# Rebalancing of sparse expert rows and GELU steps against the routing phases, with earlier weight loads and moved ScalarE and TensorE steps

A Trainium2 kernel in raw Bass, reviewed for correctness before it was run.

## The reference

~~~python
import math
import jax, jax.numpy as jnp
from jax import lax
import numpy as np
D_MODEL = 2048
BATCH = 1
SEQ = 512
DEPTH = 1
N_MEM = 256
MEM_HEADS = 4
MEM_HEAD_DIM = 128
MEM_WIDTH = MEM_HEADS * MEM_HEAD_DIM
MLA_HEADS = 8
QK_NOPE = 128
QK_ROPE = 64
V_HEAD = 128
Q_LORA = 512
KV_LORA = 512
ROPE_THETA = 10000.0
MAX_POS_OFFSET = 4096
Q_BLOCK = 128
MLA_WIDTH = MLA_HEADS * V_HEAD
LRU_WIDTH = 1024
LRU_BLOCKS = 8
LRU_BLOCK_DIM = LRU_WIDTH // LRU_BLOCKS
CONV_WIDTH = 4
CONV_PAD_LEFT = 2
LRU_C = 8.0
MIX_WIDTH = MLA_WIDTH + LRU_WIDTH
SPLIT_CQ = Q_LORA
SPLIT_CKV = SPLIT_CQ + KV_LORA
SPLIT_KPE = SPLIT_CKV + QK_ROPE
SPLIT_LRUX = SPLIT_KPE + LRU_WIDTH
IN_WIDTH = SPLIT_LRUX + LRU_WIDTH
PEER_HEADS = 8
N_KEYS = 128
N_EXPERTS = N_KEYS * N_KEYS
PEER_QUERY = 256
PEER_HALF = PEER_QUERY // 2
PEER_TOPK = 16
TOKEN_BLOCK = 128
DN_ALPHA = (2.0 * DEPTH) ** 0.25
DN_BETA = (8.0 * DEPTH) ** -0.25
LN_EPS = 1e-5
RMS_EPS = 1e-6
kernel_name = "hybrid_mla_rglru_peer_encoder"
def layer_norm(x, g, b):
    xf = x.astype(jnp.float32)
    mu = jnp.mean(xf, axis=-1, keepdims=True)
    var = jnp.mean(jnp.square(xf - mu), axis=-1, keepdims=True)
    return ((xf - mu) * lax.rsqrt(var + LN_EPS)).astype(x.dtype) * g + b
def rms_norm(x, g):
    xf = x.astype(jnp.float32)
    return (xf * lax.rsqrt(jnp.mean(xf * xf, axis=-1, keepdims=True) + RMS_EPS)).astype(x.dtype) * g
def rope_tables(positions, dtype):
    inv_freq = ROPE_THETA ** (-jnp.arange(0, QK_ROPE, 2, dtype=jnp.float32) / QK_ROPE)
    ang = positions.astype(jnp.float32)[..., None] * inv_freq
    return jnp.cos(ang).astype(dtype), jnp.sin(ang).astype(dtype)
def apply_rope(t, cos, sin):
    t1, t2 = jnp.split(t, 2, axis=-1)
    return jnp.concatenate([t1 * cos - t2 * sin, t2 * cos + t1 * sin], axis=-1)
def mla_attention(c_q, c_kv, k_pe, cos, sin, q_norm_g, w_uq, kv_norm_g, w_ukv):
    B, S, _ = c_q.shape
    q = (rms_norm(c_q, q_norm_g) @ w_uq).reshape(B, S, MLA_HEADS, QK_NOPE + QK_ROPE)
    q_nope = q[..., :QK_NOPE]
    q_pe = apply_rope(q[..., QK_NOPE:], cos[:, :, None, :], sin[:, :, None, :])
    kv = (rms_norm(c_kv, kv_norm_g) @ w_ukv).reshape(B, S, MLA_HEADS, QK_NOPE + V_HEAD)
    k_nope = kv[..., :QK_NOPE]
    v = kv[..., QK_NOPE:]
    k_rot = apply_rope(k_pe, cos, sin)
    scale = (QK_NOPE + QK_ROPE) ** -0.5
    nb = S // Q_BLOCK
    def to_blocks(t):
        return t.reshape(B, nb, Q_BLOCK, *t.shape[2:]).swapaxes(0, 1)
    def attend(blk):
        qn, qp = blk
        s = (jnp.einsum('bqhd,bkhd->bhqk', qn, k_nope)
             + jnp.einsum('bqhr,bkr->bhqk', qp, k_rot))
        p = jax.nn.softmax(s.astype(jnp.float32) * scale, axis=-1).astype(v.dtype)
        return jnp.einsum('bhqk,bkhd->bqhd', p, v)
    o = lax.map(attend, (to_blocks(q_nope), to_blocks(q_pe)))
    return o.swapaxes(0, 1).reshape(B, S, MLA_WIDTH)
def centred_depthwise_conv(x, w, b):
    S = x.shape[1]
    xp = jnp.pad(x, ((0, 0), (CONV_PAD_LEFT, CONV_WIDTH - 1 - CONV_PAD_LEFT), (0, 0)))
    out = b + xp[:, 0:S] * w[0]
    for k in range(1, CONV_WIDTH):
        out = out + xp[:, k:k + S] * w[k]
    return out
def rg_lru(xc, wa, ba, wx, bx, lam, reverse):
    B, S, _ = xc.shape
    xb = xc.reshape(B, S, LRU_BLOCKS, LRU_BLOCK_DIM)
    r = jax.nn.sigmoid(jnp.einsum('bsni,nij->bsnj', xb, wa).reshape(B, S, LRU_WIDTH) + ba)
    i = jax.nn.sigmoid(jnp.einsum('bsni,nij->bsnj', xb, wx).reshape(B, S, LRU_WIDTH) + bx)
    log_a = -LRU_C * r.astype(jnp.float32) * jax.nn.softplus(-lam.astype(jnp.float32))
    a = jnp.exp(log_a)
    b_in = jnp.sqrt(-jnp.expm1(2.0 * log_a)) * (i * xc).astype(jnp.float32)
    def combine(e1, e2):
        a1, b1 = e1
        a2, b2 = e2
        return a1 * a2, a2 * b1 + b2
    _, h = lax.associative_scan(combine, (a, b_in), axis=1, reverse=reverse)
    return h.astype(xc.dtype)
def memory_cross_attention(x, mem, wq, wk, wv, wo):
    B, S, _ = x.shape
    M = mem.shape[1]
    q = (x @ wq).reshape(B, S, MEM_HEADS, MEM_HEAD_DIM)
    k = (mem @ wk).reshape(B, M, MEM_HEADS, MEM_HEAD_DIM)
    v = (mem @ wv).reshape(B, M, MEM_HEADS, MEM_HEAD_DIM)
    s = jnp.einsum('bshd,bmhd->bhsm', q, k).astype(jnp.float32) * (MEM_HEAD_DIM ** -0.5)
    p = jax.nn.softmax(s, axis=-1).astype(v.dtype)
    o = jnp.einsum('bhsm,bmhd->bshd', p, v).reshape(B, S, MEM_WIDTH)
    return o @ wo
def peer_ffn(x, w_pq, sub_keys1, sub_keys2, peer_u, peer_v):
    B, S, D = x.shape
    T = B * S
    xt = x.reshape(T, D)
    q = (xt @ w_pq).reshape(T, PEER_HEADS, PEER_QUERY)
    s1 = jnp.einsum('thd,nd->thn', q[..., :PEER_HALF], sub_keys1).astype(jnp.float32)
    s2 = jnp.einsum('thd,nd->thn', q[..., PEER_HALF:], sub_keys2).astype(jnp.float32)
    v1, i1 = lax.top_k(s1, PEER_TOPK)
    v2, i2 = lax.top_k(s2, PEER_TOPK)
    cand_s = (v1[..., :, None] + v2[..., None, :]).reshape(T, PEER_HEADS, PEER_TOPK * PEER_TOPK)
    cand_i = (i1[..., :, None] * N_KEYS + i2[..., None, :]).reshape(T, PEER_HEADS, PEER_TOPK * PEER_TOPK)
    top_s, pos = lax.top_k(cand_s, PEER_TOPK)
    idx = jnp.take_along_axis(cand_i, pos, axis=-1)
    gate = jax.nn.softmax(top_s, axis=-1).astype(x.dtype)
    nb = T // TOKEN_BLOCK
    def experts(blk):
        xb, ib, gb = blk
        u_sel = jnp.take(peer_u, ib, axis=0)
        act = jax.nn.gelu(jnp.einsum('thkd,td->thk', u_sel, xb), approximate=False) * gb
        v_sel = jnp.take(peer_v, ib, axis=0)
        return jnp.einsum('thk,thkd->td', act, v_sel)
    out = lax.map(experts, (xt.reshape(nb, TOKEN_BLOCK, D),
                            idx.reshape(nb, TOKEN_BLOCK, PEER_HEADS, PEER_TOPK),
                            gate.reshape(nb, TOKEN_BLOCK, PEER_HEADS, PEER_TOPK)))
    return out.reshape(B, S, D)
def setup_inputs(seed: int = 0) -> dict:
    key = jax.random.key(seed)
    ks = iter(jax.random.split(key, 48))
    def nrm(shape, scale):
        return jax.random.normal(next(ks), shape, jnp.float32) * scale
    def gain(shape):
        return 1.0 + nrm(shape, 0.02)
    L = DEPTH
    x = nrm((BATCH, SEQ, D_MODEL), 1.0)
    mem = nrm((BATCH, N_MEM, D_MODEL), 1.0)
    offsets = jax.random.randint(next(ks), (BATCH, 1), 0, MAX_POS_OFFSET, dtype=jnp.int32)
    positions = offsets + jnp.arange(SEQ, dtype=jnp.int32)[None, :]
    in_ln_g = gain((D_MODEL,))
    in_ln_b = nrm((D_MODEL,), 0.02)
    w_in = nrm((L, D_MODEL, IN_WIDTH), D_MODEL ** -0.5)
    q_norm_g = gain((L, Q_LORA))
    w_uq = nrm((L, Q_LORA, MLA_HEADS * (QK_NOPE + QK_ROPE)), Q_LORA ** -0.5)
    kv_norm_g = gain((L, KV_LORA))
    w_ukv = nrm((L, KV_LORA, MLA_HEADS * (QK_NOPE + V_HEAD)), KV_LORA ** -0.5)
    conv_w = nrm((L, CONV_WIDTH, LRU_WIDTH), CONV_WIDTH ** -0.5)
    conv_b = nrm((L, LRU_WIDTH), 0.02)
    lru_wa = nrm((L, 2, LRU_BLOCKS, LRU_BLOCK_DIM, LRU_BLOCK_DIM), LRU_BLOCK_DIM ** -0.5)
    lru_ba = nrm((L, 2, LRU_WIDTH), 0.02)
    lru_wx = nrm((L, 2, LRU_BLOCKS, LRU_BLOCK_DIM, LRU_BLOCK_DIM), LRU_BLOCK_DIM ** -0.5)
    lru_bx = nrm((L, 2, LRU_WIDTH), 0.02)
    a0 = jax.random.uniform(next(ks), (L, 2, LRU_WIDTH), jnp.float32, 0.9, 0.999)
    s0 = a0 ** (1.0 / LRU_C)
    lru_lambda = jnp.log(s0) - jnp.log1p(-s0)
    attn_out_g = gain((L, MLA_WIDTH))
    lru_out_g = gain((L, LRU_WIDTH))
    w_out = nrm((L, MIX_WIDTH, D_MODEL), DN_BETA * MIX_WIDTH ** -0.5)
    ln1_g = gain((L, D_MODEL))
    ln1_b = nrm((L, D_MODEL), 0.02)
    w_mq = nrm((L, D_MODEL, MEM_WIDTH), D_MODEL ** -0.5)
    w_mk = nrm((L, D_MODEL, MEM_WIDTH), D_MODEL ** -0.5)
    w_mv = nrm((L, D_MODEL, MEM_WIDTH), D_MODEL ** -0.5)
    w_mo = nrm((L, MEM_WIDTH, D_MODEL), DN_BETA * MEM_WIDTH ** -0.5)
    ln2_g = gain((L, D_MODEL))
    ln2_b = nrm((L, D_MODEL), 0.02)
    w_pq = nrm((L, D_MODEL, PEER_HEADS * PEER_QUERY), D_MODEL ** -0.5)
    sub_keys1 = nrm((L, N_KEYS, PEER_HALF), PEER_HALF ** -0.5)
    sub_keys2 = nrm((L, N_KEYS, PEER_HALF), PEER_HALF ** -0.5)
    peer_u = nrm((L, N_EXPERTS, D_MODEL), D_MODEL ** -0.5)
    peer_v = nrm((L, N_EXPERTS, D_MODEL), DN_BETA)
    ln3_g = gain((L, D_MODEL))
    ln3_b = nrm((L, D_MODEL), 0.02)
    return {
        "x": x, "mem": mem, "positions": positions,
        "in_ln_g": in_ln_g, "in_ln_b": in_ln_b,
        "w_in": w_in, "q_norm_g": q_norm_g, "w_uq": w_uq, "kv_norm_g": kv_norm_g, "w_ukv": w_ukv,
        "conv_w": conv_w, "conv_b": conv_b,
        "lru_wa": lru_wa, "lru_ba": lru_ba, "lru_wx": lru_wx, "lru_bx": lru_bx, "lru_lambda": lru_lambda,
        "attn_out_g": attn_out_g, "lru_out_g": lru_out_g, "w_out": w_out,
        "ln1_g": ln1_g, "ln1_b": ln1_b,
        "w_mq": w_mq, "w_mk": w_mk, "w_mv": w_mv, "w_mo": w_mo,
        "ln2_g": ln2_g, "ln2_b": ln2_b,
        "w_pq": w_pq, "sub_keys1": sub_keys1, "sub_keys2": sub_keys2,
        "peer_u": peer_u, "peer_v": peer_v,
        "ln3_g": ln3_g, "ln3_b": ln3_b,
    }
def reference(x, mem, positions, in_ln_g, in_ln_b, w_in, q_norm_g, w_uq, kv_norm_g, w_ukv,
              conv_w, conv_b, lru_wa, lru_ba, lru_wx, lru_bx, lru_lambda,
              attn_out_g, lru_out_g, w_out, ln1_g, ln1_b,
              w_mq, w_mk, w_mv, w_mo, ln2_g, ln2_b,
              w_pq, sub_keys1, sub_keys2, peer_u, peer_v, ln3_g, ln3_b):
    cos, sin = rope_tables(positions, x.dtype)
    x = layer_norm(x, in_ln_g, in_ln_b)
    for l in range(DEPTH):
        h = x @ w_in[l]
        c_q = h[..., :SPLIT_CQ]
        c_kv = h[..., SPLIT_CQ:SPLIT_CKV]
        k_pe = h[..., SPLIT_CKV:SPLIT_KPE]
        lru_x = h[..., SPLIT_KPE:SPLIT_LRUX]
        lru_gate = h[..., SPLIT_LRUX:]
        y_attn = mla_attention(c_q, c_kv, k_pe, cos, sin, q_norm_g[l], w_uq[l], kv_norm_g[l], w_ukv[l])
        xc = centred_depthwise_conv(lru_x, conv_w[l], conv_b[l])
        h_fwd = rg_lru(xc, lru_wa[l, 0], lru_ba[l, 0], lru_wx[l, 0], lru_bx[l, 0], lru_lambda[l, 0], False)
        h_bwd = rg_lru(xc, lru_wa[l, 1], lru_ba[l, 1], lru_wx[l, 1], lru_bx[l, 1], lru_lambda[l, 1], True)
        y_lru = (h_fwd + h_bwd) * jax.nn.gelu(lru_gate)
        y_mix = jnp.concatenate([rms_norm(y_attn, attn_out_g[l]), rms_norm(y_lru, lru_out_g[l])], axis=-1)
        x = layer_norm(DN_ALPHA * x + y_mix @ w_out[l], ln1_g[l], ln1_b[l])
        y_mem = memory_cross_attention(x, mem, w_mq[l], w_mk[l], w_mv[l], w_mo[l])
        x = layer_norm(DN_ALPHA * x + y_mem, ln2_g[l], ln2_b[l])
        y_ffn = peer_ffn(x, w_pq[l], sub_keys1[l], sub_keys2[l], peer_u[l], peer_v[l])
        x = layer_norm(DN_ALPHA * x + y_ffn, ln3_g[l], ln3_b[l])
    return x
_drawn_inputs = setup_inputs
def setup_inputs(seed=0):
    import zlib
    import numpy as np
    out = dict(_drawn_inputs(seed))
    spreads = {}
    factors = {'q_norm_g': 2.681,
     'lru_ba': 5.804,
     'lru_bx': 4.269,
     'attn_out_g': 2.675,
     'ln3_g': 8.077,
     'ln3_b': 8.147,
     'lru_out_g': 3.074}
    for name, (base, spread) in spreads.items():
        noise = np.random.default_rng([zlib.crc32(name.encode()), seed]).standard_normal(out[name].shape)
        drawn = base * np.exp(spread * noise) if base else spread * noise
        out[name] = __import__('jax').numpy.asarray(drawn.astype(out[name].dtype))
    for name, factor in factors.items():
        out[name] = (out[name] * factor).astype(out[name].dtype)
    return out
~~~

## The kernel before

This version passed the check below.

Parts that the change does not touch are left out, as marked.

~~~python
import math
from contextlib import ExitStack
import numpy as np
import concourse.bass as bass
from concourse import mybir
F32 = mybir.dt.float32
I32 = mybir.dt.int32
U32 = mybir.dt.uint32
ALU = mybir.AluOpType
ACT = mybir.ActivationFunctionType
AX = mybir.AxisListType.X
P = 128
D = 2048
S = 512
NB = S // P
KT = D // P
MEM = 256
MH = 4
HEADS = 8
NOPE = 128
ROPE = 64
LORA = 512
LW = 1024
NL = LW // P
PH = 8
NK = 128
TOPK = 16
HK = PH * TOPK
HALVES = 2 * PH
CQ, CKV, KPE, LRUX = 512, 1024, 1088, 2112
ALPHA = 2.0 ** 0.25
LN_EPS = 1e-5
RMS_EPS = 1e-6
ATT_SCALE = (NOPE + ROPE) ** -0.5
MEM_SCALE = 128.0 ** -0.5
TW = 1024
NW = 8
BANK = 512
ARENA = 53184
C_CONVW, C_CONVB, C_BA, C_BX, C_LAM, C_QG, C_KVG, C_AG, C_LG, C_FREQ, C_SIGN = 0, 32, 40, 56, 72, 88, 92, 96, 104, 112, 113
NCOL = 114
TWO_PI_A = 6.28125
TWO_PI_B = float(np.float32(round((2 * math.pi - TWO_PI_A) * 2 ** 20) / 2 ** 20))
TWO_PI_C = float(2 * math.pi - TWO_PI_A - TWO_PI_B)
ROUND = 12582912.0
SCORE_BANKS = [4, 5, 2, 3]
QUAD = [0, 1, 2, 3]
DB = 2
DT = DB * P
ET = 4
CH = 2 * TOPK
HC = 2
TG = 32
PW = 2 * TW
SLOTS = 4
TILES = [40, 32, 32, 24]
FIRST = [sum(TILES[:g]) for g in range(4)]
GCAP = max(TILES)
PQ_AFTER = [2, 5, 8, 11]
TURN_AFTER = 17
ONEHOT_FROM = 19
RSTEPS = 2 * HK // 4
HALVES_BEFORE = 37
ROWS_BEFORE = HALVES_BEFORE // 2 + 1
POSITIONS = sum(TILES) - TILES[0] + sum(TILES)
def half_pos(k):
    return 3 + (k - HALVES_BEFORE) * (POSITIONS - 6) // (2 * RSTEPS - HALVES_BEFORE)
ROUTE_POS = {8: 2, 15: 3}
W_UNITS = ([f"mix0.{h}.{c}" for h in range(2) for c in QUAD] + ["mix2.0", "b0.q", "mix2.1"]
           + [f"b0.wo{c}" for c in QUAD] + ["mix2.2", "b0.pq0", "mix2.3", "b0.pq1"] + [f"mix31.{c}" for c in QUAD]
           + ["b0.pq2", "d.q", "b0.pq3"] + [f"d.wo{c}" for c in QUAD] + ["b1.q", "d.pq0"]
           + [f"b1.wo{c}" for c in QUAD] + ["d.pq1", "d.pq2", "d.pq3"])
for _t in range(TILES[0]):
    W_UNITS.append(f"U0.{_t}")
    if _t in PQ_AFTER:
        W_UNITS.append(f"b1.pq{PQ_AFTER.index(_t)}")
for _g in range(4):
    W_UNITS += [f"V{_g}.{c}.{l}" for c in QUAD for l in range(TILES[_g] // ET)]
    if _g < 3:
        W_UNITS += [f"U{_g + 1}.{t}" for t in range(TILES[_g + 1])]
def weigh_pos(q):
    if q < TILES[0] // 8:
        return (0, 1, 2, 3, 5)[q]
    g = max(k for k in range(4) if FIRST[k] // 8 <= q)
    i = q - FIRST[g] // 8
    start = sum(TILES[:g]) + sum(TILES[1:g])
    return start + 12 + 8 * i if 8 * i + 8 < TILES[g] else start + TILES[g] + 1
GATES_AFTER = {q: 2 * sum(1 for k in range(2 * RSTEPS) if half_pos(k) < weigh_pos(q - 2)) + 5 for q in range(5, NK // 8)}
def pairs_of(unit):
    if unit[:4] == "mix0":
        return 2
    return 1 if unit[0] in "UV" or ".wo" in unit else 4
W_AT, _n = {}, 0
for _u in W_UNITS:
    _n += pairs_of(_u)
    W_AT[_u] = _n
PE_STEPS = ([f"b0.x1T{q}" for q in QUAD] + ["b0.qT", "b0.sc", "b0.pT", "b0.pv"] + [f"b0.x2T{q}" for q in QUAD]
            + ["b0.pqT0", "b0.key0", "b0.pqT1", "b0.key1", "b0.pqT2", "b0.key2"]
            + [f"d.x1T{g}" for g in range(8)] + ["d.sc0", "d.sc1", "b0.pqT3", "b0.key3", "d.pT0", "d.pT1", "d.pv"]
            + [f"b1.x1T{q}" for q in QUAD] + ["b1.qT", "b1.sc"] + [f"d.x2T{g}" for g in range(8)]
            + ["d.key0.0", "d.key0.1", "b1.pT", "b1.pv", "d.key1.0", "d.key1.1", "d.key2.0", "d.key2.1"]
            + [f"b1.x2T{q}" for q in QUAD] + ["d.key3.0", "d.key3.1"]
            + [f"b1.{n}{c}" for c in QUAD for n in ("pqT", "key")])
PE_AT = {n: k + 1 for k, n in enumerate(PE_STEPS)}
ACT_STEPS = ([f"b0.x1T{q}" for q in QUAD] + ["b0.q", "b0.qT", "b0.exp", "b0.pT", "b0.pv"]
             + [f"b0.x2T{q}" for q in QUAD] + ["b0.pq0", "b0.pqT0", "b0.key0", "b0.pq1", "b0.pqT1", "b0.key1",
                                               "b0.pq2", "b0.pqT2", "b0.key2"]
             + [f"d.x1T{g}" for g in range(8)] + ["d.q", "d.exp0", "d.exp1", "b0.pq3", "b0.pqT3", "b0.key3",
                                                  "d.pT0", "d.pT1", "d.pv"]
             + [f"b1.x1T{q}" for q in QUAD] + ["b1.q", "b1.qT", "b1.exp"] + [f"d.x2T{g}" for g in range(8)]
             + ["d.pq0", "d.key0.0", "d.key0.1", "b1.pT", "b1.pv", "d.pq1", "d.key1.0", "d.key1.1",
                "d.pq2", "d.key2.0", "d.key2.1"] + [f"b1.x2T{q}" for q in QUAD]
             + ["d.pq3", "d.key3.0", "d.key3.1"] + [f"b1.{n}{c}" for c in QUAD for n in ("pq", "pqT", "key")])
ACT_AT = {n: k + 1 for k, n in enumerate(ACT_STEPS)}
DVE_STEPS = ([f"mix0.{c}" for c in QUAD] + ["ln1_0", "mix2.0", "b0.max", "b0.prob", "mix2.1"]
             + [f"b0.wo{c}" for c in QUAD] + ["b0.x2", "mix2.2", "mix2.3", "ln1_2"]
             + [f"mix{b}.{c}" for c in QUAD for b in (3, 1)] + ["ln1_3", "ln1_1", "d.max0", "d.max1", "d.prob0", "d.prob1"]
             + [f"d.wo{c}.{tb}" for c in QUAD for tb in range(DB)] + ["d.x2_0", "d.x2_1", "b1.max", "b1.prob"]
             + [f"b1.wo{c}" for c in QUAD] + ["b1.x2"])
DVE_AT = {n: k + 1 for k, n in enumerate(DVE_STEPS)}
V1_FROM = 13
GELU_AT = [16 * k for k in range(1, 4)]
U2_FROM = 2 * HALVES_BEFORE + 6
V2_FROM = 2 * HALVES_BEFORE + 30
def buffer_turns(starts):
    last, turns = {}, []
    for r in range(4 * RSTEPS):
        open_now = [e for e in range(len(starts)) if starts[e] <= r]
        e = min(open_now, key=lambda k: last.get(k, -1))
        turns.append((e, last.get(e)))
        last[e] = r
    return turns
U_TURNS = buffer_turns([0, 0, U2_FROM])
V_TURNS = buffer_turns([0, V1_FROM, V2_FROM])
def fills(turns, r):
    return sum(1 for k in range(r + 1) if turns[k][0] == turns[r][0])
def chunk_of(j):
    return j // 8 if j < RSTEPS // 2 else 12 + (j - RSTEPS // 2) // 8
class InOrder:
    def __init__(self, eng, sem):
# ... lines 141 to 154 left out
def build(nc, x, memT, pos, cols_d, w_once, w_mix, w_row, w_feat, wq_pairs, lru_w, keysT, gains, peer_u, peer_v,
          peer_ut, peer_vt, gates_d, out):
    N_ONCE = w_once.shape[0]
    with ExitStack() as ctx:
        def sem(name):
            return ctx.enter_context(nc.semaphore(name))
        base = nc.sbuf_base
        arena = ctx.enter_context(nc.sbuf_tensor("arena", [P, ARENA], F32))
        at0 = [0]
        def place(name, cols, at=None, dt=F32):
            at = at0[0] if at is None else at
            at0[0] = at + cols
            assert at + cols <= ARENA, (name, at + cols)
            v = arena[:, at:at + cols]
            return v if dt == F32 else v.bitcast(dt)
        X = place("X", NB * D, 0)
        A = place("A", KT * S, 8192)
        KN, V = A[:, 0:4096], A[:, 4096:8192]
        Y = place("Y", KT * S, 16384)
        MEMT = Y[:, 0:KT * MEM]
        W = place("W", NW * TW, 24576)
        W2 = [W[:, s * PW:(s + 1) * PW] for s in range(SLOTS)]
        KM = place("KM", MH * MEM, 32768)
        VM = place("VM", 2 * 512, 33792)
        C = place("C", 8 * S, 34816)
        GAIN_G, GAIN_B = C[:, 0:D], C[:, D:2 * D]
        SC, SC2, MISC = 38912, 43008, 51712
        at0[0] = SC
        COS, SINS, KR = (place(n, S) for n in ("cos", "sins", "kr"))
        RS = place("rs", S)
        SQ = [place(f"sq{e}", S) for e in range(2)]
        TMP, TMP2 = place("tmp", S), place("tmp2", S)
        assert at0[0] == SC2
        LX = [place(f"lx{e}", S + 4) for e in range(2)]
        XC1 = [place(f"xc{e}", S) for e in range(2)]
        LWT = [place(f"lw{e}", 4 * P) for e in range(2)]
        R_ = [place(f"r{d}", S) for d in range(2)]
        I_ = [place(f"i{d}", S) for d in range(2)]
        D_ = [place(f"d{d}", S) for d in range(2)]
        H_ = [place(f"h{d}", S) for d in range(2)]
        at0[0] = SC2
        WQ = place("wq", 1536)
        at0[0] += 512
        QN = [place(f"qn{e}", S) for e in range(2)]
        QR = place("qr", S)
        PM = [place(f"pm{e}", S) for e in range(4)]
        PT = place("pt", 4 * S)
        VH = [place(f"vh{e}", 4 * P) for e in range(2)]
        assert at0[0] == MISC
        UB = [place("u0", D, 8192), place("u1", D, 10240), place("u2", D, SC2)]
        VB = [place("v0", D, 12288), place("v1", D, 22528), place("v2", D, SC2 + 2 * D)]
        ACC = place("acc", D, 14336)
        ACC1 = X[:, 0:D]
        XTD = place("xT dense", DB * D, 16384)
        SCR1 = place("dense scratch", 2048, 20480)
        QTD, OTD = SCR1[:, 0:1024], SCR1[:, 1024:2048]
        QF = [SCR1[:, e * 1024:(e + 1) * 1024] for e in range(2)]
        OH = [SCR1[:, e * 1024:(e + 1) * 1024] for e in range(2)]
        G = place("g", GCAP * DT, 32768)
        XT = place("xT", D, SC)
        PR, PRT = place("pr", 1024), place("prT", 1024)
        QB = [PR[:, e * 512:(e + 1) * 512] for e in range(2)]
        QT, OT = PRT[:, 0:512], PRT[:, 512:1024]
# ... lines 218 to 220 left out
        DPR, DPRT = place("dense probs", 2048, SC2), place("dense probs T", 2048)
        WS = place("gate staging", NK * TG, SC2)
        WD = [SCR1, place("gates of tiles", 2048, SC2 + D)]
        SKR = place("key scores", 4 * 512)
        SK = [SKR[:, e * 512:(e + 1) * 512] for e in range(4)]
        CAND = place("cand", CH * TOPK)
        EQ = CAND
        TV = place("top values", 2 * CH)
        TI = place("top index", 2 * CH, dt=U32)
        TIF = place("top index as float", 2 * CH)
        CP = place("chosen places", CH, dt=U32)
        CA = place("first part", CH, dt=U32)
        CB = place("second part", CH, dt=U32)
        CAF, CBF = place("caf", CH), place("cbf", CH)
        S1, S2 = place("s1", CH), place("s2", CH)
        CV, GATE = place("chosen sums", HK), place("gate", HK)
        IDX = place("idx", DB * HK, dt=I32)
# ... lines 238 to 241 left out
        IDENT = place("ident", P)
        ONES = place("ones", P)
        IOTA = place("iota", NK)
        C4 = place("c4", 16)
        SM = place("small", 256)
        DOT = [place(f"dot{e}", 4) for e in range(2)]
        GEL = [place(f"gel{e}", 4) for e in range(2)]
        AV = [place(f"act{e}", 4) for e in range(2)]
        TB = arena[:, at0[0]:at0[0] + 3 * DT]
        assert at0[0] + 3 * DT <= ARENA
        COLS = place("cols", NCOL)
        KEYS = place("keys", 2 * NK)
        STATS, MV, RSTD, NEWTON = SM[:, 0:24], SM[:, 24:26], SM[:, 26:27], SM[:, 27:28]
        GS, GR = SM[:, 48:50], SM[:, 56:58]
        STATS3 = [SM[:, 112 + 24 * e:136 + 24 * e] for e in range(2)]
        MV3, RSTD3, NEWTON3 = SM[:, 200:204], SM[:, 204:206], SM[:, 206:208]
        LM = [SM[:, 64 + 16 * k:80 + 16 * k] for k in range(6)]
        MX, NMX, RSUM, RINV = ([SM[:, 64 + 16 * u + 4 * k:68 + 16 * u + 4 * k] for u in range(3)] for k in range(4))
# ... lines 260 to 263 left out
        ps = ctx.enter_context(nc.psum_tensor("ps", [P, 8, BANK], F32))
        def bank(k, n=BANK):
            return ps[:, k, 0:n]
        def two_banks(k):
            return ps[:, k:k + 2, :].rearrange("p a n -> p (a n)")
        def col(k):
            return COLS[:, k:k + 1]
        def xrow(b):
            return X[:, b * D:(b + 1) * D]
        consts_set = sem("consts_set")
        consts2_set = sem("consts2_set")
        cols_in = sem("cols_in")
        keys_in = sem("keys_in")
        x_in = [sem(f"x_in{b}") for b in range(NB)]
        mem_in = [sem(f"mem_in{e}") for e in range(2)]
        pos_in = sem("pos_in")
        gain0_in, gain1_in, gain2_in, gain3_in = (sem(f"gain{k}_in") for k in range(4))
        w_full = [sem(f"w_full{s}") for s in range(NW)]
        w_used = sem("w_used")
        mem_ev = sem("mem_ev")
        ln0_done = sem("ln0_done")
# ... lines 285 to 315 left out
        pool_tick = sem("pool_tick")
        dve_done, dve_tick, act_tick = sem("dve_done"), sem("dve_tick"), sem("act_tick")
        block = ctx.enter_context(nc.Block())
        @block.sync
        def _(sp):
            half = KT * MEM // 2
            sp.dma_start(MEMT[:, 0:half], memT[:, 0:half]).then_inc(mem_in[0], 16)
            sp.dma_start(W[:, 0:TW], w_once[0]).then_inc(w_full[0], 16)
            sp.dma_start(MEMT[:, half:2 * half], memT[:, half:2 * half]).then_inc(mem_in[1], 16)
            sp.dma_start(COLS, cols_d).then_inc(cols_in, 16)
            for s in range(1, NW):
                sp.dma_start(W[:, s * TW:(s + 1) * TW], w_once[s]).then_inc(w_full[s], 16)
            for b in range(NB):
                sp.dma_start(X[:, b * D:(b + 1) * D], x[b * P:(b + 1) * P, :]).then_inc(x_in[b], 16)
                if b == 0:
                    sp.dma_start(GAIN_G, gains[0:1, :].partition_broadcast(P)).then_inc(gain0_in, 16)
                    sp.dma_start(GAIN_B, gains[1:2, :].partition_broadcast(P)).then_inc(gain0_in, 16)
            sp.dma_start(KEYS, keysT).then_inc(keys_in, 16)
            sp.dma_start(TMP.bitcast(I32), pos.partition_broadcast(P)).then_inc(pos_in, 16)
            with sp.Fori(1, N_ONCE // NW) as i:
                for s in range(NW):
                    sp.wait_ge(w_used, i * NW + (s - NW + 1))
                    sp.dma_start(W[:, s * TW:(s + 1) * TW],
                                 w_once[bass.ds(i * NW + s, 1), :, :].rearrange("t p n -> p (t n)")
                                 ).then_inc(w_full[s], 16)
            done = N_ONCE // NW * NW
            for t in range(done, N_ONCE):
                sp.wait_ge(w_used, t - NW + 1)
                sp.dma_start(W[:, (t - done) * TW:(t - done + 1) * TW], w_once[t]).then_inc(w_full[t - done], 16)
            at = [0]
            def pair(src, unit):
                n = at[0]
                s = (n + 1) % SLOTS
                if n < SLOTS:
                    sp.wait_ge(w_used, N_ONCE - 2 * SLOTS + 2 + 2 * n)
                else:
                    sp.wait_ge(wb_used, n - SLOTS + 1)
                sp.dma_start(W2[s], src).then_inc(wb_full[s], 16)
# ... lines 354 to 358 left out
            MQ, MO, PQ = 0, 4, 8
# ... lines 360 to 376 left out
            for c in QUAD:
                pairs(w_row, MO + c, 1, f"d.wo{c}")
            pairs(w_row, MQ, 4, "b1.q")
            pairs(w_feat, 4, 4, "d.pq0")
            for c in QUAD:
                pairs(w_row, MO + c, 1, f"b1.wo{c}")
            for c in (1, 2, 3):
                pairs(w_feat, 4 + 4 * c, 4, f"d.pq{c}")
# ... lines 385 to 393 left out
            def beside(p):
# ... lines 395 to 408 left out
                for g in range(4):
                    if p == start + 2 * TILES[g] + SLOTS and g == 2:
                        sp.wait_ge(wb_used, W_AT[f"V2.3.{TILES[2] // ET - 1}"])
                        sp.dma_start(GAIN3_G, gains[6:7, :].partition_broadcast(P)).then_inc(gain3_in, 16)
                        sp.dma_start(GAIN3_B, gains[7:8, :].partition_broadcast(P)).then_inc(gain3_in, 16)
                    start += 2 * TILES[g]
            p = 0
# ... lines 416 to 439 left out
        def _(pool):
# ... lines 441 to 470 left out
            pool.wait_ge(qn_mm, HEADS)
            pool.dma_start(GAIN_G, gains[4:5, :].partition_broadcast(P)).then_inc(gain2_in, 16)
            pool.dma_start(GAIN_B, gains[5:6, :].partition_broadcast(P)).then_inc(gain2_in, 16)
            pool.wait_ge(pv_mm, HEADS + 2)
            pool.dma_start(GAIN1_G, gains[2:3, :].partition_broadcast(P)).then_inc(gain1_in, 16)
            pool.dma_start(GAIN1_B, gains[3:4, :].partition_broadcast(P)).then_inc(gain1_in, 16)
            def load_gates(q):
                pool.wait_ge(g_ready, q - 1)
# ... lines 479 to 512 left out
        def _(pe):
            def tile_wait(t, ahead=0):
                pe.wait_ge(w_full[t % NW], ahead * (16 // NW) + 16 * (t // NW + 1))
            def tile(t):
                return W[:, (t % NW) * TW:(t % NW + 1) * TW]
# ... lines 518 to 520 left out
            for h in range(MH):
                for half in range(2):
# ... lines 523 to 525 left out
                    for k in range(8):
                        kt = half * 8 + k
                        last = pe.matmul(bank(h, MEM), tile(t)[:, k * P:(k + 1) * P], MEMT[:, kt * MEM:(kt + 1) * MEM],
                                         start=(kt == 0), stop=(kt == KT - 1))
                    last.then_inc(w_used, 1)
                    t += 1
            for j in range(8):
                tile_wait(t)
                for m in range(2):
                    for k in range(2):
                        kt = 2 * j + k
                        last = pe.matmul(bank(4 + m), MEMT[:, kt * MEM + m * P:kt * MEM + (m + 1) * P],
                                         tile(t)[:, k * 512:(k + 1) * 512], start=(kt == 0), stop=(kt == KT - 1))
                last.then_inc(w_used, 1)
                t += 1
            pe.wait_ge(consts2_set, 1)
            for b in range(NB):
                pe.wait_ge(ln0_done, b + 1)
                for q in range(4):
# ... lines 545 to 551 left out
                    last.then_inc(x0T_mm, 1)
            pe.wait_ge(x0T_ev, 4 * NB)
            pe.wait_ge(mem_ev, 6)
            def from_x0(out_ap, t, ahead):
                for half in range(2):
                    tile_wait(t + half, ahead)
                    for k in range(8):
                        kt = half * 8 + k
                        last = pe.matmul(out_ap, tile(t + half)[:, k * P:(k + 1) * P], A[:, kt * S:(kt + 1) * S],
                                         start=(kt == 0), stop=(kt == KT - 1))
                    last.then_inc(w_used, 1)
            with pe.Fori(0, NL // 2) as i:
                for e in range(2):
                    pe.wait_ge(xbank_free, i * 2 + (e + 1))
# ... lines 566 to 577 left out
            pe.wait_ge(gbank_free, NL + 2)
            def sum_over_features(n, b):
                pe.wait_ge(rms_sum, n)
                pe.matmul(bank(b), ONES, TMP2, start=True, stop=True).then_inc(rms_mm, 1)
            for j in range(8):
                if j == 4:
                    sum_over_features(1, 0)
                    pe.wait_ge(rbank_free, NL + 1)
                if j == 6:
                    pe.wait_ge(l2_ev, 3)
                    sum_over_features(2, 2)
                from_x0(bank(j), t, 0)
                t += 2
            pe.wait_ge(l2_ev, 2)
            from_x0(bank(1), t, 0)
            t += 2
            pe.wait_ge(l2_ev, 8)
            sum_over_features(3, 3)
            pe.wait_ge(rms_done, 2)
            for hh in range(HEADS // 2):
                if hh >= 2:
                    pe.wait_ge(kv_ev, 2 * hh - 2)
                tile_wait(t)
                for e in range(2):
                    for k in range(4):
                        last = pe.matmul(bank(4 + (2 * hh + e) % 4), tile(t)[:, e * 512 + k * P:e * 512 + (k + 1) * P],
                                         C[:, k * S:(k + 1) * S], start=(k == 0), stop=(k == 3))
                last.then_inc(w_used, 1)
                t += 1
            pe.wait_ge(rms_done, 3)
            pe.wait_ge(kr_done, 1)
            for half in range(2):
                if half:
                    pe.wait_ge(kv_ev, 12)
                for j in range(2):
                    tile_wait(t)
                    for b in range(NB):
                        for k in range(2):
                            kt = 2 * j + k
                            last = pe.matmul(bank(b), C[:, kt * S + b * P:kt * S + (b + 1) * P],
                                             tile(t)[:, k * 512:(k + 1) * 512], start=(kt == 0), stop=(kt == 3))
                    last.then_inc(w_used, 1)
                    t += 1
            pe.wait_ge(kv_ev, 16)
            with pe.Fori(0, HEADS // 2) as hp:
                pe.wait_ge(wq_full, hp * 16 + 16)
                pe.wait_ge(qr_done, hp + 1)
# ... lines 625 to 749 left out
            def b_keys(b, c):
# ... lines 751 to 754 left out
                did(last, f"b{b}.key{c}")
            def d_turned(name, told_by):
                for g in range(8):
                    if g % 4 == 0:
# ... lines 759 to 934 left out
        def _(act):
# ... lines 936 to 947 left out
            for h in range(MH):
                act.wait_ge(w_used, 2 * (h + 1))
                evict(KM[:, h * MEM:(h + 1) * MEM], bank(h, MEM)).then_inc(mem_ev, 1)
            act.wait_ge(w_used, 16)
            for m in range(2):
                evict(VM[:, m * 512:(m + 1) * 512], bank(4 + m)).then_inc(mem_ev, 1)
# ... lines 954 to 962 left out
            with act.Fori(0, NL // 2) as i:
                for e in range(2):
                    act.wait_ge(w_used, i * 8 + (16 + 2 * e + 2))
                    act.wait_ge(conv_done, i * 2 + (e + 1))
                    evict(LX[e][:, 2:2 + S], bank(e)).then_inc(xbank_free, 1)
                for e in range(2):
                    act.wait_ge(w_used, i * 8 + (20 + 2 * e + 2))
                    tick()
                    act.activation(Y[:, bass.ds(i * 1024 + (8 + e) * S, S)], bank(2 + e), ACT.Gelu
# ... lines 972 to 997 left out
            for j in range(8):
                act.wait_ge(w_used, 48 + 2 * j + 2)
                evict(C[:, j * S:(j + 1) * S], bank(j)).then_inc(l2_ev, 1)
                if j == 1:
# ... lines 1002 to 1008 left out
            for hh in range(HEADS // 2):
                act.wait_ge(w_used, 66 + hh + 1)
                for h in (2 * hh, 2 * hh + 1):
                    evict(KN[:, h * S:(h + 1) * S], bank(4 + h % 4)).then_inc(kv_ev, 1)
            for half in range(2):
                act.wait_ge(w_used, 70 + 2 * half + 2)
                for b in range(NB):
                    evict(V[:, b * 1024 + half * 512:b * 1024 + (half + 1) * 512], bank(b)).then_inc(kv_ev, 1)
            with act.Fori(0, HEADS // 2) as hp:
                for e in range(2):
                    act.wait_ge(qn_mm, hp * 2 + (e + 1))
                    evict(QN[e], bank(e)).then_inc(qn_ev, 1)
                def exp(n):
                    act.wait_ge(nmx_done, hp * 8 + (n + 1))
                    act.wait_ge(t_mm, hp * 8 + (n + 1))
# ... lines 1024 to 1090 left out
            def keys(b, c):
                to_ring(c if b == 0 else 12 + c, 7, f"b{b}.key{c}")
            def d_turned(name):
                for g in range(8):
                    product(f"d.{name}{g}")
# ... lines 1096 to 1100 left out
            def d_keys(c, tb):
                to_ring(4 + 2 * c + tb, 4 + (c % 2) * 2 + tb, f"d.key{c}.{tb}")
            def gate_exps(n):
                c = (n - 4) // 2 if 4 <= n < 12 else n % 4
                act.wait_ge(top_done, n + 1)
                act.activation(GATE[:, c * CH:(c + 1) * CH], GATE[:, c * CH:(c + 1) * CH], ACT.Exp).then_inc(gate_exp, 1)
            steps = [0]
            def gelu_rows():
                j = steps[0]
                steps[0] += 1
# ... lines 1111 to 1127 left out
            queries(0)
            exps("b0.max", PR, 6, 0, "b0.exp")
            memory(0)
            turned(0, "x2T")
            pq(0, 0)
            pq_turned(0, 0)
            keys(0, 0)
            act.activation(ACC, xrow(0), ACT.Copy, scale=ALPHA).then_inc(acc_ready, 1)
            pq(0, 1)
            pq_turned(0, 1)
            keys(0, 1)
            gate_exps(0)
            gelu_rows()
            gate_exps(1)
            gelu_rows()
            gelu_rows()
            pq(0, 2)
            pq_turned(0, 2)
            keys(0, 2)
            d_turned("x1T")
            gelu_rows()
            product("d.q")
            did(evict(QTD, two_banks(4)), "d.q")
            gate_exps(2)
            for tb in range(DB):
                exps(f"d.max{tb}", DPR[:, tb * 1024:(tb + 1) * 1024], 2 * tb, 1 + tb, f"d.exp{tb}")
            pq(0, 3)
            pq_turned(0, 3)
            keys(0, 3)
            for tb in range(DB):
                product(f"d.pT{tb}")
                did(evict(DPRT.rearrange("p (n t) -> p n t", n=8)[:, :, tb * P:(tb + 1) * P],
                          two_banks(2 * tb).rearrange("p (n t) -> p n t", n=8)), f"d.pT{tb}")
            product("d.pv")
            did(evict(OTD, two_banks(4)), "d.pv")
            gate_exps(3)
            gelu_rows()
            queries(1)
            exps("b1.max", PR, 6, 0, "b1.exp")
            d_turned("x2T")
            gelu_rows()
            d_pq(0)
            d_keys(0, 0)
            d_keys(0, 1)
            gelu_rows()
            memory(1)
            gate_exps(4)
            gelu_rows()
            d_pq(1)
            d_keys(1, 0)
            d_keys(1, 1)
            gate_exps(5)
            d_pq(2)
            gelu_rows()
            d_keys(2, 0)
            d_keys(2, 1)
            turned(1, "x2T")
            gate_exps(6)
            gelu_rows()
            d_pq(3)
            d_keys(3, 0)
            d_keys(3, 1)
            for t in range(0, ONEHOT_FROM - 3, 2):
                if t == 6:
                    gate_exps(9)
                gelu_dense(0, t)
                if t == 0:
                    gate_exps(7)
                    gelu_rows()
                    pq(1, 0)
                if t == 2:
                    pq_turned(1, 0)
                    gate_exps(8)
                    keys(1, 0)
                if t == 4:
                    gelu_rows()
                    pq(1, 1)
                    pq_turned(1, 1)
                if t == 6:
                    keys(1, 1)
                    gelu_rows()
                    pq(1, 2)
                if t == 8:
                    pq_turned(1, 2)
                    gate_exps(10)
                    keys(1, 2)
                    gelu_rows()
                if t == 10:
                    pq(1, 3)
                    pq_turned(1, 3)
                    gate_exps(11)
                if t == 12:
                    keys(1, 3)
                    gelu_rows()
            act.wait_ge(tb_mm, 1)
            turn = two_banks(4)
            evict(TB, turn[:, 0:3 * DT]).then_inc(tb_ev, 1)
            t = ONEHOT_FROM // 2 * 2 - 2
            for n in range(DT // 4):
                if n % 8 == 1:
                    gelu_dense(0, t)
                    t += 2
                if n in GELU_AT:
                    gelu_rows()
                stage_gates(n)
            gelu_rows()
            for t in range(t, TILES[0], 2):
                gelu_dense(0, t)
                if t == TILES[0] - 6:
                    gate_exps(12)
            gate_exps(13)
            assert steps[0] == ROWS_BEFORE, steps
            def rows_until(p):
                while steps[0] < RSTEPS and half_pos(2 * steps[0] - 1) <= p:
                    gelu_rows()
                if p in ROUTE_POS:
                    gate_exps(12 + ROUTE_POS[p])
            p = 0
            for g in range(4):
# ... lines 1247 to 1258 left out
        def _(dve):
# ... lines 1260 to 1297 left out
            link(dve.scalar_tensor_tensor(out=C4, in0=LM[5], scalar=8.0, in1=LM[2], op0=ALU.mult, op1=ALU.add))
            dve.wait_ge(gain0_in, 32)
            for b in range(NB):
                dve.wait_ge(x_in[b], 16)
                xb = X[:, b * D:(b + 1) * D]
                norm(xb, xb, GAIN_G, GAIN_B).then_inc(ln0_done, 1)
            dve.wait_ge(pos_in, 16)
            link(dve.tensor_copy(RS, TMP.bitcast(I32)))
# ... lines 1306 to 1375 left out
            rms(2, 8, 2, 4, C_KVG, C)
            dve.wait_ge(w_used, 66)
            dve.tensor_tensor(KR, bank(1), COS, ALU.mult)
            link(swapped(bank(1)))
# ... lines 1380 to 1514 left out
            def row(k):
                row_ahead(k)
                row_add(k)
            def some_rows(n):
                for k in range(rows[0], rows[0] + n):
                    row(k)
# ... lines 1521 to 1531 left out
            def weigh(q, i):
                dve.wait_ge(gl_done, 4 * q + 4)
                if q < 5:
                    dve.wait_ge(wd_in[q % 2], 16 * (q // 2 + 1))
                else:
                    dve.wait_ge(wd_in_late[q % 2], 16 * ((q - 5) // 2 + 1))
                g = G[:, i * 8 * DT:(i + 1) * 8 * DT].rearrange("p (e g t) -> p e g t", e=8, t=TG)
                dve.tensor_tensor(g, g, WD[q % 2].rearrange("p (g e t) -> p e g t", e=8, t=TG), ALU.mult
                                  ).then_inc(g_ready, 1)
            def add_dense(g, c):
                dve.wait_ge(wb_used, W_AT[f"V{g}.{c}.{TILES[g] // ET - 1}"])
                for tb in range(DB):
                    xs = X[:, (2 + tb) * D + c * 512:(2 + tb) * D + (c + 1) * 512]
                    add = bank(4 + (c % 2) * 2 + tb)
                    if g == 0:
                        last = dve.scalar_tensor_tensor(out=xs, in0=xs, scalar=ALPHA, in1=add, op0=ALU.mult, op1=ALU.add)
                    else:
                        last = dve.tensor_tensor(xs, xs, add, ALU.add)
                    last.then_inc(x_added, 1)
            def d_route(n, between):
                b, c = 2 + n % 2, n // 2 - 2
                best_keys(n, f"d.key{c}.{n % 2}")
                some_rows(between)
                best_pairs(b, c)
            def d_gates(n):
# ... lines 1557 to 1563 left out
            biggest(6, 0, "b0.sc", "b0.max")
            probs(PR, 0, "b0.exp", "b0.prob")
            add_mix(2, 1, 1, "mix2.1")
            for c in QUAD:
                add_memory(0, c, 4 + c, f"b0.wo{c}", f"b0.wo{c}")
            layer_norm(0, "b0.wo3", GAIN_G, GAIN_B, "b0.x2")
            add_mix(2, 2, 2, "mix2.2")
            best_keys(0, "b0.key0")
# ... lines 1572 to 1580 left out
            best_pairs(0, 1)
            some_rows(2)
            gates(1, 0, 1)
            for c in QUAD:
                for k, b in enumerate((3, 1)):
                    add_mix(b, c, (c % 2) * 2 + k, f"mix31.{c}")
                if c < 2:
                    some_rows(4)
            first_norm(3, "mix3.3")
            first_norm(1, "mix1.3")
            best_keys(2, "b0.key2")
            best_pairs(0, 2)
            some_rows(2)
            for tb in range(DB):
                biggest(2 * tb, 1 + tb, f"d.sc{tb}", f"d.max{tb}")
            gates(2, 0, 2)
            for tb in range(DB):
                probs(DPR[:, tb * 1024:(tb + 1) * 1024], 1 + tb, f"d.exp{tb}", f"d.prob{tb}")
            best_keys(3, "b0.key3")
            some_rows(4)
            for c in QUAD:
                for tb in range(DB):
                    add_memory(2 + tb, c, (c % 2) * 2 + tb, f"d.wo{c}", f"d.wo{c}.{tb}")
                if c == 0:
                    best_pairs(0, 3)
            layer_norm(2, "d.wo3.0", GAIN_G, GAIN_B, "d.x2_0")
            layer_norm(3, "d.wo3.1", GAIN_G, GAIN_B, "d.x2_1")
            gates(3, 0, 3)
            biggest(6, 0, "b1.sc", "b1.max")
            some_rows(2)
            probs(PR, 0, "b1.exp", "b1.prob")
            some_rows(6)
            d_route(4, 2)
            for c in QUAD:
                add_memory(1, c, 4 + c, f"b1.wo{c}", f"b1.wo{c}")
            some_rows(2)
            d_gates(4)
            d_route(5, 2)
            layer_norm(1, "b1.wo3", GAIN_G, GAIN_B, "b1.x2")
            d_gates(5)
            some_rows(2)
            for n in range(6, 12):
                d_route(n, 2)
                some_rows(2)
                d_gates(n)
            dve.wait_ge(tb_ev, 1)
            for n in range(DT // 4):
# ... lines 1628 to 1630 left out
                if n % 4 == 3:
                    row_add(rows[0])
                    rows[0] += 1
            best_keys(12, "b1.key0")
            best_pairs(1, 0)
            some_rows(2)
            gates(12, 1, 0)
            best_keys(13, "b1.key1")
            best_pairs(1, 1)
            assert rows[0] == 2 * HALVES_BEFORE, rows
            def rows_until(p):
                while rows[0] < 4 * RSTEPS and half_pos(rows[0] // 2) <= p:
                    some_rows(2)
                if p in ROUTE_POS:
                    c = ROUTE_POS[p]
                    best_keys(12 + c, f"b1.key{c}")
                    best_pairs(1, c)
                if p == 3:
# ... lines 1649 to 1651 left out
            def last_stats(c):
                for tb in range(DB):
                    dve.wait_ge(x_added, 24 + 2 * c + tb + 1)
                    last = dve.bn_stats(STATS3[tb][:, 6 * c:6 * c + 6], X[:, (2 + tb) * D + c * 512:(2 + tb) * D + (c + 1) * 512])
                return last
            p = 0
            for g in range(4):
# ... lines 1659 to 1702 left out
def kernel(**a):
    import concourse.bacc as bacc
    from concourse.bass_utils import run_bass_kernel_spmd as run
    def f(name):
        return np.asarray(a[name])
    def tiles(w, width=TW):
        k, n = w.shape[0] // P, w.shape[1]
        t = w.reshape(k, P, n).transpose(1, 0, 2).reshape(P, k * n)
# ... lines 1711 to 1764 left out
    args = [nc.dram_tensor(k, v.shape, mybir.dt.from_np(v.dtype), kind="ExternalInput").ap() for k, v in arrays.items()]
    out = nc.dram_tensor("y", (S, D), F32, kind="ExternalOutput").ap()
    gates_d = nc.dram_tensor("dense_gates", (DT // TG, P, NK * TG), F32, kind="Internal").ap()
# ... lines 1768 to 1771 left out
~~~

## The change

The change performs six fewer sparse expert rows before the dense tiles, so that the attention, memory and routing work of that phase finishes sooner. It re-spreads the matching ScalarE GELU steps and lets the dense x2 transposes be evicted before the block-1 softmax. At the start of the kernel the second ring of weight tiles is interleaved with the x loads. The third RMS sum is issued behind the first k-projection pair, and the last gate weighting of each tile group after the first moves one position earlier.

~~~diff
--- before.py
+++ after.py
@@ -59,9 +59,9 @@
 PQ_AFTER = [2, 5, 8, 11]
 TURN_AFTER = 17
 ONEHOT_FROM = 19
 RSTEPS = 2 * HK // 4
-HALVES_BEFORE = 37
+HALVES_BEFORE = 34
 ROWS_BEFORE = HALVES_BEFORE // 2 + 1
 POSITIONS = sum(TILES) - TILES[0] + sum(TILES)
 def half_pos(k):
     return 3 + (k - HALVES_BEFORE) * (POSITIONS - 6) // (2 * RSTEPS - HALVES_BEFORE)
@@ -83,9 +83,9 @@
         return (0, 1, 2, 3, 5)[q]
     g = max(k for k in range(4) if FIRST[k] // 8 <= q)
     i = q - FIRST[g] // 8
     start = sum(TILES[:g]) + sum(TILES[1:g])
-    return start + 12 + 8 * i if 8 * i + 8 < TILES[g] else start + TILES[g] + 1
+    return start + 12 + 8 * i if 8 * i + 8 < TILES[g] else start + TILES[g]
 GATES_AFTER = {q: 2 * sum(1 for k in range(2 * RSTEPS) if half_pos(k) < weigh_pos(q - 2)) + 5 for q in range(5, NK // 8)}
 def pairs_of(unit):
     if unit[:4] == "mix0":
         return 2
@@ -106,9 +106,9 @@
              + [f"b0.x2T{q}" for q in QUAD] + ["b0.pq0", "b0.pqT0", "b0.key0", "b0.pq1", "b0.pqT1", "b0.key1",
                                                "b0.pq2", "b0.pqT2", "b0.key2"]
              + [f"d.x1T{g}" for g in range(8)] + ["d.q", "d.exp0", "d.exp1", "b0.pq3", "b0.pqT3", "b0.key3",
                                                   "d.pT0", "d.pT1", "d.pv"]
-             + [f"b1.x1T{q}" for q in QUAD] + ["b1.q", "b1.qT", "b1.exp"] + [f"d.x2T{g}" for g in range(8)]
+             + [f"b1.x1T{q}" for q in QUAD] + ["b1.q", "b1.qT"] + [f"d.x2T{g}" for g in range(8)] + ["b1.exp"]
              + ["d.pq0", "d.key0.0", "d.key0.1", "b1.pT", "b1.pv", "d.pq1", "d.key1.0", "d.key1.1",
                 "d.pq2", "d.key2.0", "d.key2.1"] + [f"b1.x2T{q}" for q in QUAD]
              + ["d.pq3", "d.key3.0", "d.key3.1"] + [f"b1.{n}{c}" for c in QUAD for n in ("pq", "pqT", "key")])
 ACT_AT = {n: k + 1 for k, n in enumerate(ACT_STEPS)}
@@ -118,9 +118,9 @@
              + [f"d.wo{c}.{tb}" for c in QUAD for tb in range(DB)] + ["d.x2_0", "d.x2_1", "b1.max", "b1.prob"]
              + [f"b1.wo{c}" for c in QUAD] + ["b1.x2"])
 DVE_AT = {n: k + 1 for k, n in enumerate(DVE_STEPS)}
 V1_FROM = 13
-GELU_AT = [16 * k for k in range(1, 4)]
+GELU_AT = [16 * k + 8 for k in range(4)]
 U2_FROM = 2 * HALVES_BEFORE + 6
 V2_FROM = 2 * HALVES_BEFORE + 30
 def buffer_turns(starts):
     last, turns = {}, []
@@ -324,16 +324,21 @@
             sp.dma_start(MEMT[:, half:2 * half], memT[:, half:2 * half]).then_inc(mem_in[1], 16)
             sp.dma_start(COLS, cols_d).then_inc(cols_in, 16)
             for s in range(1, NW):
                 sp.dma_start(W[:, s * TW:(s + 1) * TW], w_once[s]).then_inc(w_full[s], 16)
-            for b in range(NB):
+            def load_x(b):
                 sp.dma_start(X[:, b * D:(b + 1) * D], x[b * P:(b + 1) * P, :]).then_inc(x_in[b], 16)
-                if b == 0:
-                    sp.dma_start(GAIN_G, gains[0:1, :].partition_broadcast(P)).then_inc(gain0_in, 16)
-                    sp.dma_start(GAIN_B, gains[1:2, :].partition_broadcast(P)).then_inc(gain0_in, 16)
+            load_x(0)
+            sp.dma_start(GAIN_G, gains[0:1, :].partition_broadcast(P)).then_inc(gain0_in, 16)
+            sp.dma_start(GAIN_B, gains[1:2, :].partition_broadcast(P)).then_inc(gain0_in, 16)
+            for s in range(NW):
+                sp.wait_ge(w_used, s + 1)
+                sp.dma_start(W[:, s * TW:(s + 1) * TW], w_once[NW + s]).then_inc(w_full[s], 16)
+                if s < 3:
+                    load_x(s + 1)
             sp.dma_start(KEYS, keysT).then_inc(keys_in, 16)
             sp.dma_start(TMP.bitcast(I32), pos.partition_broadcast(P)).then_inc(pos_in, 16)
-            with sp.Fori(1, N_ONCE // NW) as i:
+            with sp.Fori(2, N_ONCE // NW) as i:
                 for s in range(NW):
                     sp.wait_ge(w_used, i * NW + (s - NW + 1))
                     sp.dma_start(W[:, s * TW:(s + 1) * TW],
                                  w_once[bass.ds(i * NW + s, 1), :, :].rearrange("t p n -> p (t n)")
@@ -591,9 +596,8 @@
             pe.wait_ge(l2_ev, 2)
             from_x0(bank(1), t, 0)
             t += 2
             pe.wait_ge(l2_ev, 8)
-            sum_over_features(3, 3)
             pe.wait_ge(rms_done, 2)
             for hh in range(HEADS // 2):
                 if hh >= 2:
                     pe.wait_ge(kv_ev, 2 * hh - 2)
@@ -603,8 +607,10 @@
                         last = pe.matmul(bank(4 + (2 * hh + e) % 4), tile(t)[:, e * 512 + k * P:e * 512 + (k + 1) * P],
                                          C[:, k * S:(k + 1) * S], start=(k == 0), stop=(k == 3))
                 last.then_inc(w_used, 1)
                 t += 1
+                if hh == 0:
+                    sum_over_features(3, 3)
             pe.wait_ge(rms_done, 3)
             pe.wait_ge(kr_done, 1)
             for half in range(2):
                 if half:
@@ -1144,9 +1150,8 @@
             pq(0, 2)
             pq_turned(0, 2)
             keys(0, 2)
             d_turned("x1T")
-            gelu_rows()
             product("d.q")
             did(evict(QTD, two_banks(4)), "d.q")
             gate_exps(2)
             for tb in range(DB):
@@ -1159,18 +1164,17 @@
                 did(evict(DPRT.rearrange("p (n t) -> p n t", n=8)[:, :, tb * P:(tb + 1) * P],
                           two_banks(2 * tb).rearrange("p (n t) -> p n t", n=8)), f"d.pT{tb}")
             product("d.pv")
             did(evict(OTD, two_banks(4)), "d.pv")
-            gate_exps(3)
             gelu_rows()
             queries(1)
+            d_turned("x2T")
+            gate_exps(3)
             exps("b1.max", PR, 6, 0, "b1.exp")
-            d_turned("x2T")
             gelu_rows()
             d_pq(0)
             d_keys(0, 0)
             d_keys(0, 1)
-            gelu_rows()
             memory(1)
             gate_exps(4)
             gelu_rows()
             d_pq(1)
@@ -1182,12 +1186,12 @@
             d_keys(2, 0)
             d_keys(2, 1)
             turned(1, "x2T")
             gate_exps(6)
-            gelu_rows()
             d_pq(3)
             d_keys(3, 0)
             d_keys(3, 1)
+            gelu_rows()
             for t in range(0, ONEHOT_FROM - 3, 2):
                 if t == 6:
                     gate_exps(9)
                 gelu_dense(0, t)
@@ -1589,28 +1593,28 @@
             first_norm(3, "mix3.3")
             first_norm(1, "mix1.3")
             best_keys(2, "b0.key2")
             best_pairs(0, 2)
-            some_rows(2)
             for tb in range(DB):
                 biggest(2 * tb, 1 + tb, f"d.sc{tb}", f"d.max{tb}")
             gates(2, 0, 2)
             for tb in range(DB):
                 probs(DPR[:, tb * 1024:(tb + 1) * 1024], 1 + tb, f"d.exp{tb}", f"d.prob{tb}")
+            some_rows(2)
             best_keys(3, "b0.key3")
-            some_rows(4)
             for c in QUAD:
                 for tb in range(DB):
                     add_memory(2 + tb, c, (c % 2) * 2 + tb, f"d.wo{c}", f"d.wo{c}.{tb}")
                 if c == 0:
                     best_pairs(0, 3)
+                if c == 1:
+                    some_rows(2)
             layer_norm(2, "d.wo3.0", GAIN_G, GAIN_B, "d.x2_0")
             layer_norm(3, "d.wo3.1", GAIN_G, GAIN_B, "d.x2_1")
             gates(3, 0, 3)
             biggest(6, 0, "b1.sc", "b1.max")
-            some_rows(2)
             probs(PR, 0, "b1.exp", "b1.prob")
-            some_rows(6)
+            some_rows(4)
             d_route(4, 2)
             for c in QUAD:
                 add_memory(1, c, 4 + c, f"b1.wo{c}", f"b1.wo{c}")
             some_rows(2)
~~~

## The check

The check is the build for the chip, then a run in the instruction-level simulator with its race detector on. The run must end, and the outputs must be finite and agree with the reference within bounds. The ways it can end:

A. it passes
B. a data race: two accesses to the same memory (SBUF, PSUM or DRAM) that nothing orders, a PSUM bank conflict among them
C. a semaphore race: a wait that different increments can meet, or an increment or clear that is not ordered with a wait and can change what the wait sees
D. deadlock or hang: instructions wait on each other for ever, whether the build finds the cycle, the simulator stops, or the run times out
E. NaN or inf turns up in an output or on the way
F. wrong values: finite, but they differ from the reference by more than the check allows
G. a read of memory that was never written or still holds another tile's data, or an access out of bounds
H. the build refuses the kernel: no space, an operand or instruction that the hardware rules do not allow, or a check of the builder such as low-precision accumulation
I. the chip stops the program with an error

## The review, before the run

**Counts.** On VectorE, the `some_rows` edits sum to −2+2−4+2−2−2 = −6. That takes 74 rows to 68 = 2·34, so `assert rows[0] == 2 * HALVES_BEFORE` holds. On ScalarE, two `gelu_rows()` go, one moves, and `GELU_AT` grows from 3 entries to 4. That takes 19 to 18 = `ROWS_BEFORE`. Both asserts pass.

**Start-up loads.** The unrolled trip waits `w_used >= s + 1`, which is the old loop's value at i=1, and `Fori` now starts at 2. The first eight weight tiles need only MEMT, so delaying x blocks 1 to 3 blocks nothing. Safe.

**Third RMS sum.** Bank 3 is written after `l2_ev >= 8`. The first k projections use banks 4 and 5. `rms_done >= 3` still precedes the V projection that reuses bank 3. Safe as far as shown.

**ACT_STEPS.** The list and the code both place `b1.exp` after the eight `d.x2T` steps. PE issues `b1.sc` before `d.x2T`. VectorE finishes `d.x2_0` and `d.x2_1` before `gates(3, 0, 3)`, so the moved `gate_exps(3)` can be reached. This assumes `d.x2T` avoids score banks 6 and 7; that code is not shown.

**weigh_pos.** `GATES_AFTER` is recomputed from the same function, so the constants move together. Lower risk.

**GELU steps against rows.** Call the ScalarE steps G0, G1, and so on; Gj serves rows 4j..4j+3. `half_pos(2 * steps[0] - 1)` and `GELU_AT` both fit dots computed four rows ahead. Gj then needs `row_ahead(4j-1)`, and `row_add(k)` needs G(k//4).

The new VectorE row numbers are:
- 0–9 through the mix31 loop
- 10–11 after the dense `probs`
- 12–13 in `d.wo`
- 14–17 after the b1 `probs`
- 18–19 in `d_route(4)`
- 20–21 after `b1.wo`
- 22–23 in `d_route(5)`
- 24–25 after `d_gates(5)`
- 26–27 inside `d_route(6, 2)`
- 28–29 in the following `some_rows(2)`
- then `d_gates(6)` and `best_keys(7)`

The new ScalarE order is:
- G3 after `d.pv`
- G4 after `b1.exp`
- G5 after `gate_exps(4)`
- G6 after `d_pq(2)`
- G7 after `d_keys(3, 1)`

Rows up to 27 need at most G6, and nothing before G6 waits on a later VectorE step.

Rows 28–29 need G7, which sits behind `d_keys(3, 1)`. That call is `to_ring(4 + 2*3 + 1 = 11, ...)`. `SK` has four slots of 512, and one key-score item (two heads, two halves, 128 keys) fills a slot. Item 11 therefore needs item 7 consumed by `best_keys(7)`.

`to_ring`'s wait is not shown, but it must exist. Before this call ScalarE has waited only on `gate_exps(6)`, which covers `best_pairs` of item 6. Without a wait, five unread items (7 to 11) could occupy four slots, and the earlier version would have raced.

This closes a cycle:
- ScalarE sits in `d_keys(3, 1)` waiting for `best_keys(7)`.
- VectorE sits in `row_ahead(28)` waiting for G7, ahead of `best_keys(7)` in its in-order stream.

The old version avoided this. Rows before `best_keys(7)` ended at 35 and needed only G8, which was issued after `d_pq(2)`. G9 was also issued before `d_pq(3)`.

The same test on later items closes. Rows 32–33 need G8, behind item 11 and `gate_exps(7)`, both satisfied by `d_route(7)`. Rows 36–37 need G9, behind item 12, which needs `best_keys(8)`, already done. G10 to G12 follow the same pattern. In the one-hot loop, rows start at 50, so row 52 at n=9 meets G13 at n=8.

**Numerics and layout.** No dtype or arithmetic changes, so the sums keep their order.

**Least trusted place.** The `gelu_rows()` moved to after `d_keys(3, 1)`, against `some_rows(2)` in the n=6 trip.

Chances: A 13%, B 4%, C 1%, D 77%, E 0.5%, F 2%, G 1%, H 1.2%, I 0.3%.

Forecast: D

## The result

The version deadlocked.

~~~text
DeadlockException: Deadlock detected!
simulate(): machine quiescent with 44 timeline(s) still parked — deadlock:
  core 0 I-12061: parked on SemWait { wait: SyncWait { sync_type: semaphore, id: 180, ant_name: Some("gel_done"), wait_mode: sem_ge_imm, wait_value: Some(8), wait_reg: None }, receive_overhead_ns: 7 }
  core 0 I-12063: parked on DeviceAcquire { device: Engine { engine: DVE, component: WAIT_STAGE }, role: OTHER, parts: DeviceParts { mask: 65535, mode: 0 } }
  core 0 I-12066: parked on DeviceAcquire { device: Engine { engine: DVE, component: WAIT_STAGE }, role: OTHER, parts: DeviceParts { mask: 65535, mode: 0 } }
  core 0 I-1308: parked on SemWait { wait: SyncWait { sync_type: semaphore, id: 178, ant_name: Some("u_free"), wait_mode: sem_ge_imm, wait_value: Some(33), wait_reg: None }, receive_overhead_ns: 8 }
  core 0 I-14758: parked on DeviceAcquire { device: Engine { engine: DVE, component: WAIT_STAGE }, role: OTHER, parts: DeviceParts { mask: 65535, mode: 0 } }
  core 0 I-409: parked on SemWait { wait: SyncWait { sync_type: semaphore, id: 168, ant_name: Some("wb_used"), wait_mode: sem_ge_imm, wait_value: Some(113), wait_reg: None }, receive_overhead_ns: 0 }
  core 0 I-5134: parked on DeviceAcquire { device: Engine { engine: PE, component: WAIT_STAGE }, role: OTHER, parts: DeviceParts { mask: 65535, mode: 0 } }
  core 0 I-5134: parked on SemWait { wait: SyncWait { sync_type: semaphore, id: 170, ant_name: Some("steps_ev"), wait_mode: sem_ge_imm, wait_value: Some(73), wait_reg: None }, receive_overhead_ns: 29 }
  core 0 I-5135: parked on DeviceAcquire { device: Engine { engine: PE, component: WAIT_STAGE }, role: OTHER, parts: DeviceParts { mask: 65535, mode: 0 } }
  core 0 I-5136: parked on DeviceAcquire { device: Engine { engine: PE, component: WAIT_STAGE }, role: OTHER, parts: DeviceParts { mask: 65535, mode: 0 } }
  core 0 I-5137: parked on DeviceAcquire { device: Engine { engine: PE, component: WAIT_STAGE }, role: OTHER, parts: DeviceParts { mask: 65535, mode: 0 } }
  core 0 I-5139: parked on DeviceAcquire { device: Engine { engine: PE, component: WAIT_STAGE }, role: OTHER, parts: DeviceParts { mask: 65535, mode: 0 } }
  core 0 I-5140: parked on DeviceAcquire { device: Engine { engine: PE, component: WAIT_STAGE }, role: OTHER, parts: DeviceParts { mask: 65535, mode: 0 } }
  core 0 I-5141: parked on DeviceAcquire { device: Engine { engine: PE, component: WAIT_STAGE }, role: OTHER, parts: DeviceParts { mask: 65535, mode: 0 } }
[cut]
~~~

## The repair

A later version passed the same check. Against the failing version:

~~~diff
--- before.py
+++ after.py
@@ -1182,21 +1182,21 @@
             d_keys(1, 1)
             gate_exps(5)
             d_pq(2)
             gelu_rows()
             d_keys(2, 0)
             d_keys(2, 1)
             turned(1, "x2T")
             gate_exps(6)
             d_pq(3)
+            gelu_rows()
             d_keys(3, 0)
             d_keys(3, 1)
-            gelu_rows()
             for t in range(0, ONEHOT_FROM - 3, 2):
                 if t == 6:
                     gate_exps(9)
                 gelu_dense(0, t)
                 if t == 0:
                     gate_exps(7)
                     gelu_rows()
                     pq(1, 0)
                 if t == 2:
~~~

## Why

The cycle runs between ScalarE's stream and VectorE's stream.

**Which row waits.** The row assert passed, since the fault came in `simulate()`, so the row numbers can be counted back from 68:
- The last `some_rows(2)` takes rows 66–67.
- The `n % 4 == 3` trips of the 64-trip loop take rows 50–65.
- `for n in range(6, 12)` takes rows 26–49.

In the n=6 trip, rows 26–27 run inside `d_route(6, 2)`, and rows 28–29 run in the `some_rows(2)` after it. `d_gates(6)` and then `d_route(7, 2)`, which begins with `best_keys(7)`, come later.

**Which step it needs.** Numbering ScalarE's `gelu_rows()` calls from G0, G6 follows `d_pq(2)` and G7 follows `d_keys(3, 1)`. If one step serves four rows, rows 28–31 need eight steps. The tool shows exactly this: `gel_done` with `wait_value: Some(8)`, and other entries queued for the DVE wait stage.

**The cycle in code order.**
- ScalarE: `gate_exps(6)`, `d_pq(3)`, `d_keys(3, 0)`, `d_keys(3, 1)`, then G7.
- VectorE: `best_keys(6)`, rows 26–27, `best_pairs` of item 6, row 28, then `d_gates(6)` and `best_keys(7)`.

`d_keys(3, 1)` writes key-score item 11. With the four slots of `SK` taken in turn, it reuses the slot of item 7, which `best_keys(7)` reads. ScalarE stops before G7 until `best_keys(7)` runs. VectorE stops at row 28, ahead of `best_keys(7)`, until G7 runs.

**TensorE is not the cause.** In `ACT_STEPS`, `d.key3.1` is step 72 and `b1.pq0` is step 73. The PE entry waits for `steps_ev` at 73, which is the eviction of `b1.pq0`. In `PE_STEPS`, `b1.pqT0`, the turn of that product, comes after both `d.key3` products. The entry `wb_used` at 113 agrees: `W_UNITS` reaches 111 with `b1.pq0` and 112 with `U0.3`. If each pair adds one, TensorE had already used `U0.3`. Both entries are consequences of the stall.

**How the change made it.** Before the change, rows ahead of `best_keys(7)` ended at 35 and needed G8, which followed `d_pq(2)`. Taking away six rows and two of the earlier steps renumbered both. The same edit then moved the step after `gate_exps(6)` behind both key writes.

**The repair.** Its only edit moves that `gelu_rows()` from after `d_keys(3, 1)` to just after `d_pq(3)`. G7 now needs nothing behind `best_keys(7)`. `gate_exps(6)` waits for `top_done` at 7, which fits `best_pairs` of item 6, and that runs before row 28. Row 28 then proceeds, `best_keys(7)` frees the slot and item 11 is written. This is a cure: no wait or count is altered, and the slot stays protected.

The other edits are untouched by the repair and pass with it: the `x` loads, the third RMS sum, `weigh_pos`, `GELU_AT` and the place of `b1.exp`. Leaving the call after `gate_exps(6)` should also avoid the cycle (not run).

**Not settled.** ScalarE's own wait is not identified in the cut list, and the body of `to_ring` is left out. That it blocks on the slot is inferred from the four slots and the repair. The repair moves the call ahead of both key writes. Only the count, with item 10 needing the already consumed item 6, picks `d_keys(3, 1)`.

## On a chip

A chip would very likely hang as well: the cycle lies in the program order of two engines and their semaphore waits, not in a checker's rule. The Trainium skill's PSUM page describes the ScalarE and VectorE queues as strict FIFO, and its page on debugging hangs lists an unsatisfiable set of semaphore waits as a cause of kernel hangs. No chip run is shown.

## The review in hindsight

The review was right, and it named the cycle the run supports. The deciding step was numbering both streams after the change and setting "Rows 28–29 need G7, which sits behind `d_keys(3, 1)`" against the place of `best_keys(7)`. The tool's `gel_done` value of 8 is the wait for G7.

It could not see `to_ring`, and it argued for the slot wait rather than assuming it. Five unread items (7 to 11) could not share four slots, and ScalarE had waited only as far as item 6. It also tested the old order with the same rule and found why that order passed, which tied the fault to the moved call.

It cleared the total counts first and did not stop there. Both totals, 68 rows and 18 steps, were right in a version that deadlocked.

## What to carry to other kernels

When work is moved between two in-order engines that feed each other, matching totals and passing asserts prove nothing about order. Renumber every item on both sides, and for each wait check that what it needs is issued before anything that depends on code behind that wait. Count a ring of buffers as such a dependency: writing item n into a four-slot ring needs item n−4 to have been read. Removing a few items can shift the later pairings, so repeat the check along the rest of both streams.
